# A change to a kernel

A Trainium2 kernel in raw Bass. Each change is traced through the code before it is run; then its result is given, and at the end why.

## The inputs

From the reference program:

~~~python
D_MODEL = 1024
BATCH = 1
SEQ = 512
DEPTH = 1
DEC_BATCH = 8
DEC_SEQ = 4
PAST_LEN = 1024
PAGE_SIZE = 128
HEAD_DIM = 64
MIX_WIDTH = D_MODEL
ATTN_HEADS = 8
KV_HEADS = 2
GROUP = ATTN_HEADS // KV_HEADS
ATTN_WIDTH = ATTN_HEADS * HEAD_DIM
KV_WIDTH = KV_HEADS * HEAD_DIM
N_BRANCH = 3
BLOCK_CMP = 32
STRIDE_CMP = 16
CMP_RATIO = BLOCK_CMP // STRIDE_CMP
CMP_HIDDEN = 2 * HEAD_DIM
SEL_BLOCK = 64
TOP_BLOCKS = 16
WINDOW = 512
Q_BLOCK = 128
POOL_WIDTH = MIX_WIDTH - ATTN_WIDTH
POOL_WINDOWS = (2, 4, 8, 16)
POOL_GROUPS = len(POOL_WINDOWS)
POOL_GROUP_WIDTH = POOL_WIDTH // POOL_GROUPS
POOL_MAX = max(POOL_WINDOWS)
POOL_STATE = POOL_MAX - 1
IN_COLS = ATTN_WIDTH + 2 * N_BRANCH * KV_WIDTH + N_BRANCH * ATTN_HEADS + POOL_WIDTH
PEER_HEADS = 8
N_KEYS = 128
N_EXPERTS = N_KEYS * N_KEYS
D_KEY = 256
PEER_TOPK = 16
PEER_BLOCK = 128
ALIBI_MAX_BIAS = 8.0
RMS_EPS = 1e-6
NEG_INF = -1e30
FORCE_BONUS = 1e4
SCALE = HEAD_DIM ** -0.5
~~~

The reference program's inputs, by name, type and shape:

~~~text
x_prompt: float32 [1, 512, 1024]
x_sample: float32 [8, 4, 1024]
cache_cmp: float32 [1, 80, 128, 2, 2, 64]
cache_sel: float32 [1, 80, 128, 2, 2, 64]
cache_win: float32 [1, 8, 512, 2, 2, 64]
state_pool: float32 [1, 8, 15, 512]
page_table: int32 [8, 8]
norm1_g: float32 [1, 1024]
w_in: float32 [1, 1024, 1816]
q_norm_g: float32 [1, 64]
k_norm_g: float32 [1, 3, 64]
cmp_pos: float32 [1, 2, 32, 64]
cmp_w1: float32 [1, 2, 2048, 128]
cmp_w2: float32 [1, 2, 128, 64]
pool_w: float32 [1, 4, 128, 128]
pool_scale: float32 [1, 512]
w_out: float32 [1, 1024, 1024]
norm2_g: float32 [1, 1024]
peer_wq: float32 [1, 1024, 2048]
peer_subkeys: float32 [1, 8, 2, 128, 128]
expert_u: float32 [1, 16384, 1024]
expert_v: float32 [1, 16384, 1024]
~~~

## The kernel

This version passes the check below. Parts that the changes do not touch are left out, as marked.

~~~python
import numpy as np
from contextlib import ExitStack
import concourse.bass as bass
from concourse import mybir
F32 = mybir.dt.float32
F32R = mybir.dt.float32r
BF16 = mybir.dt.bfloat16
I32 = mybir.dt.int32
U32 = mybir.dt.uint32
ALU = mybir.AluOpType
ACT = mybir.ActivationFunctionType
AX = mybir.AxisListType
P = 128
# ... lines 14 to 18 left out
HALF = T // 2
# ... lines 20 to 32 left out
PH, NKEY, TOPK = 8, 128, 16
# ... lines 34 to 41 left out
NQR = 32
ND = T - P - NQR
NR = P + NQR
FULL = ND // P
TB = 8
NKEEP = 16
NGRP = ND // TB
NCHUNK = ND // 32
LATE = ("c_ident", "c_mean_d", "c_eps", "c_iota")
RING_OUT = NZT
RING_Q = RING_OUT + KC
RING_U = RING_Q + 2 * PH
def constants():
# ... lines 55 to 67 left out
    c["c_slope"] = np.broadcast_to(slope.T.reshape(1, NH), (P, NH))
# ... lines 69 to 88 left out
    c["c_blk"] = np.broadcast_to(np.arange(NBLK)[None, :], (P, NBLK))
    cnt = np.stack([w / np.minimum(np.arange(16) + 1, w) for w in POOLW])
    c["c_pool_fix"] = np.broadcast_to(cnt.reshape(1, 64), (P, 64))
    c["c_eps"] = np.full((P, 1), EPS)
    c["c_iota"] = np.broadcast_to(np.arange(P)[None, :], (P, P))
# ... lines 94 to 100 left out
def memory(nc, ctx):
    sb = lambda n, s, d=F32: ctx.enter_context(nc.sbuf_tensor("sb_" + n, s, d))
    sem = lambda n: ctx.enter_context(nc.semaphore(n))
    return sb, sem
def project(nc, g):
    with ExitStack() as ctx:
        sb, sem = memory(nc, ctx)
# ... lines 108 to 110 left out
        at = {x: i for i, x in enumerate(ITEMS)}
# ... lines 112 to 140 left out
        first_in, head_in, cw_in, pool_in, rows_in = map(sem, ("first_in", "head_in", "cmp_w_in", "pool_w_in", "rows_in"))
        x_in = [sem(f"x_in{k}") for k in range(4)]
        xg_ready, sq_ready, sq_used, std_ready = map(sem, ("xg_ready", "sq_ready", "sq_used", "std_ready"))
        item_mm, item_out, mix_out = map(sem, ("item_mm", "item_out", "mix_out"))
        hsq, hms, hstd_ready, hn = map(sem, ("head_sq", "head_ms", "head_std", "head_normed"))
        cmp_mm, cmp_act, cmp_dve, turn_mm, turn_out = map(sem, ("cmp_mm", "cmp_act", "cmp_dve", "turn_mm", "gates_out"))
# ... lines 147 to 150 left out
        filled, chain, diffed = map(sem, ("u_filled", "u_chain", "u_diffed"))
        block = ctx.enter_context(nc.Block())
        @block.sync
        def _(sp):
            for d, s in ((norm1[:, :], "norm1"), (g.c["c_mean_d"][:, :], "c_mean_d"), (g.c["c_eps"][:, :], "c_eps")):
                sp.dma_start(d, g.a[s]).then_inc(first_in, 16)
            for k in range(4):
                sp.dma_start(g.xT[:, 2 * k:2 * k + 2, :], g.a["xT"][:, 2 * k:2 * k + 2, :]).then_inc(x_in[k], 16)
                if k in (1, 2):
                    t = k - 1
                    sp.dma_start(g.ring[t][:, :], g.a["w_in"][TILES[t]]).then_inc(g.ring_in[t], 16)
            sp.dma_start(g.ring[2][:, :], g.a["w_in"][TILES[2]]).then_inc(g.ring_in[2], 16)
# ... lines 163 to 176 left out
            for t in range(3, RING_OUT + 2):
                sp.wait_ge(item_mm, at[TILES[t - 3]] + 1)
                w = g.a["w_in"][TILES[t]] if t < RING_OUT else g.a["w_out"][t - RING_OUT]
                sp.dma_start(g.ring[t % 3][:, :], w).then_inc(g.ring_in[t % 3], 16)
# ... lines 181 to 202 left out
        def _(pe):
            pe.wait_ge(first_in, 48)
            def item(i):
                x = ITEMS[i]
                b = 2 * (i % 2)
                if i >= 2:
                    if str(ITEMS[i - 2]).startswith("mix"):
                        pe.wait_ge(mix_out, i - 1 - at["mix0"])
                    else:
                        pe.wait_ge(item_out, sum(not str(y).startswith("mix") for y in ITEMS[:i - 1]))
# ... lines 213 to 223 left out
                else:
                    t = TILES.index(x)
                    pe.wait_ge(g.ring_in[t % 3], 16 * (t // 3) + 16)
                    for h in range(2):
                        for k in range(KC):
                            last = nc.tensor.matmul(bank(g, b + h)[:, 0:HALF], g.ring[t % 3][:, k * P:(k + 1) * P], xg[:, k, h * HALF:(h + 1) * HALF],
# ... lines 230 to 247 left out
            for k in range(KC):
# ... lines 249 to 253 left out
                for h in range(2):
                    last = nc.tensor.matmul(bank(g, h)[:, 0:HALF], g.ring[0][:, k * P:(k + 1) * P], xg[:, k, h * HALF:(h + 1) * HALF],
                                            start=(k == 0), stop=(k == KC - 1))
            last.then_inc(item_mm, 1)
            for i in range(1, len(ITEMS)):
# ... lines 259 to 304 left out
                if i == 18:
# ... lines 306 to 308 left out
                    for n, tile in enumerate((7, 9)):
# ... lines 310 to 377 left out
        def _(dve):
# ... lines 379 to 383 left out
            def out(x):
# ... lines 385 to 387 left out
                for h in range(2):
                    cols = slice(h * HALF, (h + 1) * HALF)
                    if x == "gates":
                        last = nc.vector.tensor_tensor(zg[0:24, cols], bank(g, b + h)[0:24, 0:HALF], rstd[0:24, cols], ALU.mult)
                    else:
                        last = nc.vector.tensor_tensor(g.zT[:, x, cols], bank(g, b + h)[:, 0:HALF], rstd[:, cols], ALU.mult)
# ... lines 394 to 401 left out
            def pool_group(k):
# ... lines 403 to 416 left out
                nc.vector.scalar_tensor_tensor(out=diff[:, k, 0:SEQ], in0=src[:, PST:NW], scalar=1.0 / POOLW[k], in1=ext[:, k, PST:NW],
                                               op0=ALU.mult, op1=ALU.subtract)
                nc.vector.scalar_tensor_tensor(out=diff[:, k, SEQ:T].rearrange("p (b n) -> p b n", b=DB), in0=exts(src)[:, :, PST:SW_],
                                               scalar=1.0 / POOLW[k], in1=exts(ext[:, k])[:, :, PST:SW_], op0=ALU.mult, op1=ALU.subtract).then_inc(diffed, 1)
# ... lines 421 to 473 left out
def attend(nc, g):
    with ExitStack() as ctx:
        sb, sem = memory(nc, ctx)
# ... lines 477 to 496 left out
        h0 = g.ring[1][:, :].rearrange("p (k b n) -> p k b n", k=4, b=EB)
# ... lines 498 to 513 left out
        sel_mm, win_mm, sel_max, win_max, biased, exps, diags, turned, t_act, t_dve, o_mm, o_out = map(sem, (
            "sel_mm", "win_mm", "sel_max", "win_max", "biased", "exps", "diags", "turned", "t_act", "t_dve", "o_mm", "o_out"))
        c_mm, c_sub, c_exp, c_wt, c_turn, c_out, chain = map(sem, ("c_mm", "c_sub", "c_exp", "c_wt", "c_turn", "c_out", "chain"))
        page_in = [sem(f"page_in{e}") for e in range(2)]
        k_in, v_in = [sem(f"cache_k_in{b}") for b in range(2)], [sem(f"cache_v_in{b}") for b in range(2)]
        sub_mm, a_ready, summed, gelu, kv_mm, ksq, kms, kstd, kn, v_out = map(sem, (
            "sub_mm", "a_ready", "summed", "gelu", "kv_mm", "ksq", "kms", "kstd", "kn", "vc_out"))
        zeroed, qbd_ready, s1_mm, s1_out, s2_mm, s_bias, s_exp, p_norm, imp_mm, s_bias_sel, s_exp_sel, s_diags, s_turn, s_t_act, s_t_dve, so_mm, so_out = map(sem, (
# ... lines 522 to 527 left out
        cmp_at = {("mm", max(8 * j - 5, 0)): j for j in range(GRP)}
# ... lines 529 to 563 left out
        def _(pe):
            def scores(u):
                j, qt, gg = UNITS[u]
                half = slice(gg * HD, (gg + 1) * HD)
# ... lines 568 to 585 left out
            def values(u):
                j, qt, gg = UNITS[u]
                half = slice(gg * HD, (gg + 1) * HD)
                r = slice(32 * qt, 32 * qt + NCMP_P)
# ... lines 590 to 601 left out
            def cmp_scores(j):
                if j:
                    pe.wait_ge(c_out, j)
                for gg in range(KVH):
                    half = slice(gg * HD, (gg + 1) * HD)
# ... lines 607 to 672 left out
            def row_turn(bt, part):
                if part == 0:
# ... lines 675 to 678 left out
                for k in range(8 * part, min(8 * part + 8, 15)):
# ... lines 680 to 682 left out
            def row_values(bt):
# ... lines 684 to 686 left out
                for b in range(BPT):
                    cols = slice(32 * b, 32 * b + 32)
                    vals = [vs[:, b, k] for k in range(8)] + [vw[:, b, k] for k in range(4)] + \
                        [g.v_sel[0:ST, 4], g.v_win[0:ST, 4], g.vc_s[0:NCMP_S, bt * BPT + b]]
                    for k, v in enumerate(vals):
                        last = nc.tensor.matmul(bank(g, 6)[:, cols], v, pt_[0:PIECES[k][2], k, cols], start=(k == 0), stop=(k == 14))
                last.then_inc(so_mm, 1)
            pe.wait_ge(g.rest_in, rest)
            for s in slots:
                if ("mm", s) in cmp_at:
                    cmp_scores(cmp_at["mm", s])
# ... lines 698 to 708 left out
                for bt, b in enumerate(ROW_SLOTS):
# ... lines 710 to 726 left out
        def _(act):
# ... lines 728 to 743 left out
            def put_out(u):
                j, qt, gg = UNITS[u]
                half = slice(gg * HD, (gg + 1) * HD)
# ... lines 747 to 756 left out
            for s in slots:
# ... lines 758 to 778 left out
                for bt, b in enumerate(ROW_SLOTS):
# ... lines 780 to 786 left out
                    if s in (b + 5, b + 6):
                        part = s - b - 5
                        act.wait_ge(s_turn, 2 * bt + part + 1)
                        nc.scalar.activation(pt_[:, 8 * part:8 * part + 4], bank(g, 6).rearrange("p (k n) -> p k n", k=4), ACT.Copy).then_inc(s_t_act, 1)
# ... lines 791 to 799 left out
        def _(dve):
# ... lines 801 to 805 left out
            def maxima(u):
# ... lines 807 to 812 left out
                for br, mm, done in ((0, sel_mm, sel_max), (1, win_mm, win_max)):
                    dve.wait_ge(mm, u + 1)
# ... lines 815 to 841 left out
            def cmp_maxima(j):
# ... lines 843 to 847 left out
                link(nc.vector.tensor_tensor(by_head(x), by_head(bank(g, 5)[:, 0:256].rearrange("p (x n) -> p x n", n=32)[:, :, 0:NCMP_P]),
                                             g.c["c_cmp_p"][:, :].rearrange("p (q n) -> p q n", q=QT)[:, None].broadcast_to([P, 2, QT, NCMP_P]), ALU.add))
                link(nc.vector.tensor_reduce(out=mxc[:, :], in_=x, axis=AX.X, op=ALU.max))
                nc.vector.tensor_tensor(x, x, mxc[:, :, None].broadcast_to([P, 8, NCMP_P]), ALU.subtract).then_inc(c_sub, 1)
            def cmp_weights(j):
# ... lines 853 to 858 left out
                link(nc.vector.tensor_tensor(w, w, g.c["c_row_valid"][:, None, :].broadcast_to([P, 2, QT]), ALU.mult))
                nc.vector.tensor_tensor(x, x, wc[:, :, None].broadcast_to([P, 8, NCMP_P]), ALU.mult).then_inc(c_wt, 1)
# ... lines 861 to 893 left out
            def rows_dropped(bt):
# ... lines 895 to 900 left out
                link(nc.vector.scalar_tensor_tensor(out=pen[:, 1:NBLK - 1], in0=imp[:, 1:NBLK - 1], scalar=drop[:, 0:1], in1=g.c["c_blk"][:, 1:NBLK - 1],
                                                    op0=ALU.is_equal, op1=ALU.mult))
                link(nc.vector.tensor_reduce(out=drop[:, 1:2], in_=pen[:, 1:NBLK - 1], axis=AX.X, op=ALU.max))
                link(nc.vector.tensor_scalar(pen[:, :], g.c["c_blk"][:, :], drop[:, 1:2], NEG, ALU.is_equal, ALU.mult))
                sv = ss[:, 0:PAST].rearrange("p (k x) -> p k x", x=SELB)
                link(nc.vector.tensor_tensor(sv, sv, pen[:, :, None].broadcast_to([P, NBLK, SELB]), ALU.add))
# ... lines 907 to 915 left out
            def rows_turned(bt, part):
                dve.wait_ge(s_turn, 2 * bt + part + 1)
                if part == 0:
# ... lines 919 to 922 left out
            def rows_out(bt):
                dve.wait_ge(so_mm, bt + 1)
                for gg in range(KVH):
                    half = slice(gg * HD, (gg + 1) * HD)
# ... lines 927 to 934 left out
            for s in slots:
                if ("mm", s) in cmp_at:
                    cmp_maxima(cmp_at["mm", s])
# ... lines 938 to 945 left out
                if s == 3:
                    dve.wait_ge(zeroed, 1)
                    for gg in range(KVH):
                        half = slice(gg * HD, (gg + 1) * HD)
# ... lines 950 to 957 left out
                for bt, b in enumerate(ROW_SLOTS):
# ... lines 959 to 972 left out
def output_and_queries(nc, g):
    with ExitStack() as ctx:
        sb, sem = memory(nc, ctx)
# ... lines 976 to 983 left out
        n_in, k_in = sem("n2_in"), sem("keys_in")
        tile_mm, h_added, hg_ready, q_out = map(sem, ("tile_mm", "h_added", "hg_ready", "q_out"))
        sq_ready, sq_used, std_ready, rstd_ready, xn_ready, hi_ready = map(sem, (
            "sq2_ready", "sq2_used", "std2_ready", "rstd2_ready", "xn2_ready", "hi_ready"))
        s_mm, s_act, s_dve, y_mm, y_out, x_mm, h_stored, chain, x4_ready = map(sem, (
# ... lines 989 to 994 left out
        def _(sp):
            sp.dma_start(norm2[:, :], g.a["norm2"]).then_inc(n_in, 16)
            for t in range(RING_OUT + 2, RING_U + 3):
# ... lines 998 to 1005 left out
                sp.dma_start(g.ring[t % 3][:, :], w).then_inc(g.ring_in[t % 3], 16)
# ... lines 1007 to 1012 left out
        def _(pe):
            def weights(t):
                pe.wait_ge(g.ring_in[t % 3], 16 * (t // 3) + 16)
                return g.ring[t % 3]
# ... lines 1017 to 1068 left out
            last.then_inc(y_mm, 1)
            for i in range(1, NQ):
                project(i)
                if i == 1:
# ... lines 1073 to 1077 left out
                    last.then_inc(y_mm, 1)
# ... lines 1079 to 1093 left out
        def _(pool):
            for n, (x, done) in enumerate(((g.xT, h_added), (xn, xn_ready))):
# ... lines 1096 to 1100 left out
        def _(dve):
# ... lines 1102 to 1128 left out
            for i in range(NQ):
# ... lines 1130 to 1134 left out
                if 2 <= i <= KC + 1:
                    dve.wait_ge(hi_ready, i - 1)
                    dve.wait_ge(xn_ready, i - 1)
                    nc.vector.tensor_tensor(g.x_lo[:, i - 2], xn[:, i - 2, 0:ND], g.x_hi[:, i - 2], ALU.subtract)
# ... lines 1139 to 1146 left out
        def _(act):
# ... lines 1148 to 1154 left out
            act.wait_ge(y_mm, 1)
            nc.scalar.activation(g.rows_y[:, :], bank(g, 6, 2), ACT.Copy).then_inc(y_out, 1)
            act.wait_ge(y_mm, 2)
# ... lines 1158 to 1177 left out
def rows_done(v):
    if v < NKEY:
        return max(0, v - 4) * NR // (NKEY - 5)
    return NR + min(NR, max(0, v - NKEY - 1) * NR // 118)
def row_order():
    n = list(range(P, NR)) + list(range(P))
    return [("u", i) for i in range(NR)] + [("v", i) for i in n]
def choices(nc, g, link):
# ... lines 1186 to 1188 left out
    def best(S, rows):
# ... lines 1190 to 1192 left out
        for n, k in enumerate(rows):
# ... lines 1194 to 1196 left out
        for n, k in enumerate(rows):
            last = nc.vector.max(out=sv[:, k, 8:16], in_=rest[:, n])
        link(last)
        for n, k in enumerate(rows):
            last = nc.vector.max_index(out=si[:, k, 8:16], in_max=sv[:, k, 8:16], in_values=rest[:, n])
        link(last)
    def pairs(heads):
        v = sv[:, :, :].rearrange("p (h c) k -> p h c k", c=2)
        for h in heads:
            first, second = v[:, h, 0], v[:, h, 1]
            nc.vector.tensor_tensor(cand[:, h, 0:64].rearrange("p (a b) -> p a b", a=4), first[:, 0:4, None].broadcast_to([P, 4, TOPK]),
                                    second[:, None, :].broadcast_to([P, 4, TOPK]), ALU.add)
            last = nc.vector.tensor_tensor(cand[:, h, 64:NCAND].rearrange("p (a b) -> p a b", a=12), first[:, 4:TOPK, None].broadcast_to([P, 12, 4]),
                                           second[:, None, 0:4].broadcast_to([P, 12, 4]), ALU.add)
        link(last)
    def best_pairs(heads):
        for h in heads:
            last = nc.vector.max(out=cv[:, h, 0:8], in_=cand[:, h])
        link(last)
        for n, h in enumerate(heads):
            nc.vector.max_index(out=ci[:, h, 0:8], in_max=cv[:, h, 0:8], in_values=cand[:, h])
            last = nc.vector.match_replace(out=crest[:, n], in_to_replace=cv[:, h, 0:8], in_values=cand[:, h], imm_value=-3e38)
        link(last)
        for n, h in enumerate(heads):
            last = nc.vector.max(out=cv[:, h, 8:16], in_=crest[:, n])
        link(last)
        for n, h in enumerate(heads):
            last = nc.vector.max_index(out=ci[:, h, 8:16], in_max=cv[:, h, 8:16], in_values=crest[:, n])
        link(last)
    return best, pairs, best_pairs
def experts(nc, g):
    with ExitStack() as ctx:
        sb, sem = memory(nc, ctx)
        NU = NKEY
        NV = 2 * NU
        NHC = 2 * PH
        NRAW, NROW, NGB, NHS = 3, 4, 2, 8
        ring = lambda v: g.ring[(RING_U + v) % NRAW]
        loaded = lambda v: (g.ring_in[(RING_U + v) % NRAW], 16 * ((RING_U + v) // NRAW) + 16)
        v_order = list(range(NU - NKEEP, NU)) + list(range(NU - NKEEP))
        AHEAD = 6
        PIECES = [(0, 3), (3, 6), (6, 8), (8, 10), (10, 12)]
        whi = [sb(f"w_hi{k}", [P, KC * P], F32R) for k in range(2)]
        wlo = [sb(f"w_lo{k}", [P, KC * P], F32R) for k in range(2)]
        hid = [sb(f"hid{k}", [P, ND]) for k in range(3)]
        row = [g.Sr[:, k * D:(k + 1) * D] for k in range(2)] + [sb(f"expert_row{k}", [P, D]) for k in range(NROW - 2)]
        kept = [g.Sall[:, k * ND:(k + 1) * ND] for k in range(NKEEP)]
        sv, si, cand, cv, ci = g.sv, g.si, g.cand, g.cv, g.ci
        sif = sb("sif", [P, NHC, TOPK])
        parts = cand[:, :, :].rearrange("p h k -> p (h k)")[:, 0:4 * PH * TOPK].bitcast(U32).rearrange("p (x n) -> p x n", x=4)
        partf = sb("cand_partf", [P, 4, PH * TOPK])
        ab = sb("cand_ab", [P, 2, PH * TOPK])
        hot = sb("hot", [P, PH * TOPK, TOPK])
        cf = [hot[:, :, :].rearrange("p a b -> p (a b)")[:, k * ND:(k + 1) * ND] for k in range(2)]
        slot = sb("slot", [P, 3, PH * TOPK])
        cexp = sb("cexp", [P, PH, TOPK])
        sm = sb("sm", [P, PH])
        ri = sb("ri", [P, PH])
        slotT = sb("slotT", [P, 3, ND])
        oh = [sb(f"one_hot{k}", [P, 2, TB, P]) for k in range(2)]
        chi = [g.x_lo[:, k] for k in range(2)]
        clo = [g.x_lo[:, 2 + k] for k in range(2)]
        gst = [sb(f"g_stage{k}", [P, NKEY, 32]) for k in range(2)]
        gates = [x[:, :, :].rearrange("p i t -> p (i t)")[:, 0:GE * ND].rearrange("p (c n) -> p c n", c=NCHUNK) for x in gst]
        row_e = sb("row_expert", [P, NR], I32)
        row_g = sb("row_gate", [P, NR])
        dots = sb("row_dots", [P, NR])
        quad_y = g.rows_x
        moved = [g.quad_x[0:NQR, :]] + [oh[k][0:NQR].rearrange("p a t n -> p (a t n)")[:, 0:D] for k in range(2)]
        MOVE_AT, SUM_AT, KEEP_AT = NKEY + 30, NKEY + 33, NKEY + 36
        hid_out = [sem(f"hid_out{k}") for k in range(3)]
        hid_in = [sem(f"hid_in{k}") for k in range(NHS)]
        gates_in = [sem(f"gates_in{k}") for k in range(NGB)]
        row_in = [sem(f"row_in{k}") for k in range(NROW)]
        stored = [sem("g_stored0"), sem("g_stored1")]
        w_hi, w_lo, mm, gelu, gated, c_h, c_l = map(sem, ("w_hi_done", "w_lo_done", "unit_mm", "gelu", "gated", "c_hi_done", "c_lo_done"))
# ... lines 1273 to 1279 stand in the diff
        group_at = {group_unit(n): n for n in range(NGRP)}
        turn_at = [dense_step_unit(STEPS * t + STEPS - 1) for t in range(FULL)]
        exp_at = [2, 7] + [dense_step_unit(STEPS * t + STEPS - 2) for t in range(FULL)]
        order = row_order()
        used = {x: j + 1 for j, x in enumerate(order)}
        dots_at = [next(v for v in range(NV) if rows_done(v) >= used[("u", 8 * q + 7)]) for q in range(NR // 8)]
        @block.sync
        def _(sp):
            def store(u):
                sp.wait_ge(gelu, u + 1)
                sp.dma_start(g.a["hid_dense"][u], hid[u % 3][:, :]).then_inc(hid_out[u % 3], 16)
            def load_gates(n, piece):
                if piece == 0 and n < NGB:
                    sp.wait_ge(stored[0], 16 * ((NCHUNK + 1) // 2))
                    sp.wait_ge(stored[1], 16 * (NCHUNK // 2))
                elif piece == 0:
                    sp.wait_ge(gated, GE * (n - NGB + 1))
                at = GE * 32 * (v_order[GE * n] // GE)
                cs = slice(*PIECES[piece])
                sp.dma_start(gates[n % NGB][:, cs], g.a["gates_dense"].rearrange("c p n -> p c n")[:, cs, at:at + GE * 32]).then_inc(gates_in[n % NGB], 16)
            def load_hidden(i):
                u = v_order[i]
                sp.wait_ge(gated, i - NHS + 1)
                sp.wait_ge(hid_out[u % 3], 16 * (u // 3 + 1))
                sp.dma_start(kept[i % NKEEP], g.a["hid_dense"][u]).then_inc(hid_in[i % NHS], 16)
            for v in range(NV):
                if v == NU - 1:
                    for piece in range(len(PIECES)):
                        load_gates(0, piece)
# ... lines 1309 to 1315 stand in the diff
                    store(v - 4)
                if NKEEP <= v - NU + AHEAD < NU:
                    load_hidden(v - NU + AHEAD)
                if v == NU:
                    sp.wait_ge(row_used, NR)
                    sp.dma_start(quad_y[:, :], g.a["quad_h"]).then_inc(quad_in, 16)
                if v == MOVE_AT:
                    sp.wait_ge(row_used, NR + NQR)
                    for q in range(1, 4):
                        sp.dma_start(moved[q - 1], quad_y[NQR * q:NQR * (q + 1), :]).then_inc(quad_moved, 16)
                if v == KEEP_AT:
                    sp.wait_ge(quad_added, 3)
                    sp.dma_start(g.a["out_quads"], quad_y[0:NQR, :]).then_inc(y_out, 16)
            sp.wait_ge(row_used, 2 * NR)
            sp.dma_start(g.a["out_rows"], g.rows_y[:, :]).then_inc(y_out, 16)
            for m in range(KC):
                sp.wait_ge(y_add, m + 1)
                sp.dma_start(g.a["out_y"][:, m], g.xT[:, m, 0:ND]).then_inc(y_out, 16)
            for k in range(3):
                sp.wait_ge(hid_out[k], 16 * ((NU - NKEEP - k + 2) // 3))
# ... lines 1336 to 1351 stand in the diff
                act.wait_ge(*loaded(v))
                if v >= 2:
                    act.wait_ge(mm, v - 1)
                nc.scalar.activation(whi[v % 2][:, :], ring(v)[:, :], ACT.Copy).then_inc(w_hi, 1)
                if v >= NU:
                    u = v - NU
                    act.wait_ge(gated, u + 1)
                    if u == 0:
                        act.wait_ge(mm, NU)
                    nc.scalar.activation(chi[u % 2], cf[u % 2], ACT.Copy).then_inc(c_h, 1)
            def evacuate(u):
                act.wait_ge(mm, u + 1)
                if u >= NU - NKEEP:
                    nc.scalar.activation(kept[u - NU + NKEEP], bank(g, u % 2)[:, 0:ND], ACT.Gelu_apprx_tanh).then_inc(gelu, 1)
                    return
                if u >= 3:
                    act.wait_ge(hid_out[u % 3], 16 * (u // 3))
                nc.scalar.activation(hid[u % 3][:, :], bank(g, u % 2)[:, 0:ND], ACT.Gelu_apprx_tanh).then_inc(gelu, 1)
            def turn(t):
                act.wait_ge(tr_mm, t + 1)
                nc.scalar.activation(slotT[:, :, t * P:t * P + P], bank(g, 6)[:, 0:3 * P].rearrange("p (k n) -> p k n", k=3), ACT.Copy).then_inc(tr_out, 1)
            def weigh(n):
                act.wait_ge(masks, n + 1)
                act.wait_ge(tr_out, n * TB // P + 1)
                for t in range(TB):
                    last = nc.scalar.activation(oh[n % 2][:, 1, t], oh[n % 2][:, 1, t], ACT.Copy, scale=slotT[:, 2, TB * n + t:TB * n + t + 1])
                last.then_inc(hots, 1)
            def spread(n):
                c = n // 4
                act.wait_ge(g_mm, n + 1)
                if c >= 2 and n % 4 == 0:
                    act.wait_ge(stored[c % 2], 16 * (c // 2))
                for b in range(2):
                    at = TB * (n % 4) + 4 * b
                    last = nc.scalar.activation(gst[c % 2][:, :, at:at + 4], bank(g, 2 + 2 * (n % 2) + b).rearrange("p (t i) -> p i t", t=4), ACT.Copy)
                last.then_inc(g_out, 1)
                if n % 4 == 3:
                    act.wait_ge(g_out, n + 1)
                    act.dma_start(g.a["gates_dense"][c], gst[c % 2][:, :, :].rearrange("p i t -> p (i t)")).then_inc(stored[c % 2], 16)
            prepare_weights(0)
            for v in range(NV):
                if v + 1 < NV:
                    prepare_weights(v + 1)
                if 1 <= v <= NU:
                    evacuate(v - 1)
                if v in exp_at:
                    act.wait_ge(e_in, exp_at.index(v) + 1)
                    nc.scalar.activation(cexp[:, :, :], cexp[:, :, :], ACT.Exp).then_inc(e_out, 1)
                if v - 2 in turn_at:
                    turn(turn_at.index(v - 2))
                if v - 3 in group_at:
                    spread(group_at[v - 3])
                if v - 1 in group_at:
                    weigh(group_at[v - 1])
                for q in range(NR // 8):
                    if dots_at[q] == v - 1:
                        act.wait_ge(row_used, used[("u", 8 * q + 7)])
                        nc.scalar.activation(dots[:, 8 * q:8 * q + 8], dots[:, 8 * q:8 * q + 8], ACT.Gelu_apprx_tanh).then_inc(dots_act, 1)
        @block.vector
        def _(dve):
            at = [0]
            def link(ins):
                at[0] += 1
                ins.then_inc(ch, 1)
                dve.wait_ge(ch, at[0])
            def prepare_weights(v):
                if v >= NU:
                    u = v - NU
                    if u < NKEEP:
                        dve.wait_ge(gelu, v_order[u] + 1)
                    else:
                        dve.wait_ge(hid_in[u % NHS], 16 * ((u - NKEEP) // NHS) + 16)
                    dve.wait_ge(gates_in[u // GE % NGB], 16 * len(PIECES) * (u // (GE * NGB) + 1))
                    dve.wait_ge(mm, v - 1)
                    if u >= 2:
                        dve.wait_ge(c_l, u - 1)
# ... lines 1428 to 1437 stand in the diff
            best, pairs, best_pairs = choices(nc, g, link)
            def places(nh):
                n = nh * TOPK
                nc.vector.tensor_tensor(cexp[:, 0:nh], cv[:, 0:nh], cv[:, 0:nh, 0:1].broadcast_to([P, nh, TOPK]), ALU.subtract).then_inc(e_in, 1)
                flat = ci[:, 0:nh].rearrange("p h k -> p (h k)")
                nc.vector.tensor_scalar(parts[:, 0, 0:n], flat, 4, None, ALU.logical_shift_right)
                nc.vector.tensor_scalar(parts[:, 1, 0:n], flat, 2, None, ALU.logical_shift_right)
                nc.vector.tensor_scalar(parts[:, 2, 0:n], flat, 12, None, ALU.bitwise_and)
                nc.vector.tensor_scalar(parts[:, 3, 0:n], flat, 3, None, ALU.bitwise_and)
                link(nc.vector.tensor_copy(sif[:, 0:2 * nh], si[:, 0:2 * nh]))
                link(nc.vector.tensor_copy(partf[:, :, 0:n], parts[:, :, 0:n]))
                nc.vector.scalar_tensor_tensor(out=ab[:, 0, 0:n], in0=partf[:, 1, 0:n], scalar=-12.0, in1=partf[:, 0, 0:n], op0=ALU.add, op1=ALU.max)
                link(nc.vector.scalar_tensor_tensor(out=ab[:, 1, 0:n], in0=partf[:, 0, 0:n], scalar=4.0, in1=partf[:, 2, 0:n], op0=ALU.is_lt, op1=ALU.mult))
                link(nc.vector.tensor_tensor(ab[:, 1, 0:n], ab[:, 1, 0:n], partf[:, 3, 0:n], ALU.add))
            def look_up(c, nh):
                n = nh * TOPK
                link(nc.vector.tensor_tensor(hot[:, 0:n], ab[:, c, 0:n, None].broadcast_to([P, n, TOPK]),
                                             g.c["c_iota"][:, None, 0:TOPK].broadcast_to([P, n, TOPK]), ALU.is_equal))
                sf = sif[:, 0:2 * nh].rearrange("p (h c) k -> p h c k", c=2)[:, :, c]
                hv = hot[:, 0:n].rearrange("p (h k) r -> p h k r", h=nh)
                link(nc.vector.tensor_tensor(hv, hv, sf[:, :, None, :].broadcast_to([P, nh, TOPK, TOPK]), ALU.mult))
                link(nc.vector.tensor_reduce(out=slot[:, c, 0:n], in_=hot[:, 0:n], axis=AX.X, op=ALU.add))
            def weigh(out, nh, tile):
                dve.wait_ge(e_out, tile + 1)
                link(nc.vector.tensor_reduce(out=sm[:, 0:nh], in_=cexp[:, 0:nh], axis=AX.X, op=ALU.add))
                link(nc.vector.reciprocal(ri[:, 0:nh], sm[:, 0:nh]))
                return nc.vector.tensor_tensor(out.rearrange("p (h k) -> p h k", h=nh), cexp[:, 0:nh], ri[:, 0:nh, None].broadcast_to([P, nh, TOPK]), ALU.mult)
            def dense_step(d):
                tile, step = divmod(d, STEPS)
                S = g.S[:, tile].rearrange("p (i n) -> p i n", n=NKEY)
                if step < 8:
                    best(S, (2 * step, 2 * step + 1))
                elif step == 8:
                    pairs(range(PH))
                    best_pairs((0,))
                elif step == 9:
                    best_pairs((1, 2, 3))
                elif step == 10:
                    best_pairs((4, 5))
                elif step == 11:
                    best_pairs((6, 7))
                    places(PH)
                elif step == 12:
                    if tile:
                        dve.wait_ge(tr_mm, tile)
                    look_up(0, PH)
                elif step == 13:
                    look_up(1, PH)
                else:
                    weigh(slot[:, 2], PH, tile + 2).then_inc(tr_ready, 1)
            def to_rows(first, nh, which):
                n = nh * TOPK
                link(weigh(row_g[:, first:first + n], nh, which))
                link(nc.vector.scalar_tensor_tensor(out=ab[:, 0, 0:n], in0=slot[:, 0, 0:n], scalar=float(NKEY), in1=slot[:, 1, 0:n], op0=ALU.mult, op1=ALU.add))
                nc.vector.tensor_copy(row_e[:, first:first + n], ab[:, 0, 0:n]).then_inc(row_ready, 1)
            def rows_step(step):
                Sr, Sq = (x.rearrange("p (i n) -> p i n", n=NKEY) for x in (g.Sr, g.Sp))
                if step == 0:
                    best(Sr, (NHC - 2, NHC - 1))
                elif step == 1:
                    pairs((PH - 1,))
                    best_pairs((PH - 1,))
                    places(PH)
                elif step == 2:
                    look_up(0, PH)
                elif step == 3:
                    look_up(1, PH)
                    to_rows(0, PH, 0)
                elif step == 4:
                    best(Sq, (0, 1))
                elif step == 5:
                    best(Sq, (2, 3))
                    pairs((0, 1))
                elif step == 6:
                    best_pairs((0, 1))
                    places(2)
                else:
                    look_up(0, 2)
                    look_up(1, 2)
                    to_rows(P, 2, 1)
            def one_hots(n):
                dve.wait_ge(tr_out, n * TB // P + 1)
                if n >= 2:
                    dve.wait_ge(g_mm, n - 1)
                cols = slice(TB * n, TB * n + TB)
                iota = g.c["c_iota"][:, None, :].broadcast_to([P, TB, P])
                idx = lambda k: slotT[:, k, cols][:, :, None].broadcast_to([P, TB, P])
                nc.vector.tensor_tensor(oh[n % 2][:, 0], iota, idx(0), ALU.is_equal)
                nc.vector.tensor_tensor(oh[n % 2][:, 1], iota, idx(1), ALU.is_equal).then_inc(masks, 1)
            def take_row(j):
                part, n = order[j]
                x = row[j % NROW][:, :]
                dve.wait_ge(row_in[j % NROW], 16 * (j // NROW) + 16)
                if part == "u":
                    nc.vector.tensor_tensor_reduce(out=x, in0=x, in1=(g.rows_x if n < P else g.quad_x)[:, :], scale=1.0, scalar=0.0,
                                                   op0=ALU.mult, op1=ALU.add, accum_out=dots[:, n:n + 1]).then_inc(row_used, 1)
                    return
                if n % 8 == 0:
                    dve.wait_ge(dots_act, n // 8 + 1)
                    link(nc.vector.tensor_tensor(row_g[:, n:n + 8], row_g[:, n:n + 8], dots[:, n:n + 8], ALU.mult))
                y = g.rows_y if n < P else quad_y
                if n == P:
                    dve.wait_ge(quad_in, 16)
                elif n:
                    dve.wait_ge(row_used, used[("v", n - 1)])
                nc.vector.scalar_tensor_tensor(out=y[:, :], in0=x, scalar=row_g[:, n:n + 1], in1=y[:, :],
                                               op0=ALU.mult, op1=ALU.add).then_inc(row_used, 1)
            def add_quads():
                dve.wait_ge(quad_moved, 48)
                for q in range(3):
                    if q:
                        dve.wait_ge(quad_added, q)
                    nc.vector.tensor_tensor(quad_y[0:NQR, :], quad_y[0:NQR, :], moved[q], ALU.add).then_inc(quad_added, 1)
            prepare_weights(0)
            for v in range(NV):
                if v + 1 < NV:
                    prepare_weights(v + 1)
                if v < 8:
                    rows_step(v)
                if v == SUM_AT:
                    add_quads()
                if v in dense_at:
                    dense_step(dense_at[v])
                if v in group_at:
                    one_hots(group_at[v])
                for j in range(rows_done(v - 1), rows_done(v)):
                    take_row(j)
            for m in range(KC):
                dve.wait_ge(y_mm, m + 1)
                nc.vector.tensor_tensor(g.xT[:, m, 0:ND], g.xT[:, m, 0:ND], bank(g, m)[:, 0:ND], ALU.add).then_inc(y_add, 1)
        @block.tensor
        def _(pe):
            def u_unit(u):
                pe.wait_ge(w_hi, u + 1)
                if u >= 2:
                    pe.wait_ge(gelu, u - 1)
                out, hi, lo = bank(g, u % 2)[:, 0:ND], whi[u % 2], wlo[u % 2]
# ... lines 1575 to 1581 stand in the diff
            def v_unit(u):
                v = NU + u
                hi, lo = whi[v % 2], wlo[v % 2]
                out = lambda m: bank(g, m)[:, 0:ND]
                pe.wait_ge(w_hi, v + 1)
                pe.wait_ge(c_h, u + 1)
                if u == 0:
                    pe.wait_ge(gelu, NU)
# ... lines 1590 to 1596 stand in the diff
                        nc.tensor.matmul(out(m), hi[:, cols], chi[u % 2], start=False, stop=False)
                        nc.tensor.matmul(out(m), hi[:, cols], clo[u % 2], start=False, stop=False)
                        nc.tensor.matmul(out(m), lo[:, cols], chi[u % 2], start=False, stop=True).then_inc(y_mm, 1)
# ... lines 1600 to 1606 stand in the diff
                for m in range(KC):
                    last = nc.tensor.matmul(out(m), hi[:, m * P:(m + 1) * P], clo[u % 2], start=False, stop=False)
                last.then_inc(mm, 1)
            def turn(t):
                pe.wait_ge(tr_ready, t + 1)
                if t:
                    pe.wait_ge(tr_out, t)
                for k in range(3):
                    last = nc.tensor.transpose(bank(g, 6)[:, k * P:(k + 1) * P], slot[:, k], g.c["c_ident"][:, :])
                last.then_inc(tr_mm, 1)
            def outer(n):
                pe.wait_ge(hots, n + 1)
                if n >= 2:
                    pe.wait_ge(g_out, n - 1)
                for t in range(TB):
                    last = nc.tensor.matmul(bank(g, 2 + 2 * (n % 2) + t // 4)[:, (t % 4) * P:(t % 4 + 1) * P], oh[n % 2][:, 1, t], oh[n % 2][:, 0, t],
                                            start=True, stop=True)
                last.then_inc(g_mm, 1)
            for v in range(NV):
                if v < NU:
                    u_unit(v)
                else:
                    v_unit(v - NU)
                if v - 1 in turn_at:
                    turn(turn_at.index(v - 1))
                if v - 2 in group_at:
                    outer(group_at[v - 2])
OUTS = {
    "out_kv": ((P, 6, T), F32), "out_u": ((P, 4, PST + ST), F32),
    "out_win_past": ((DB, (WIN - DS) * 2 * P), F32), "out_pool_past": ((DB, (PST - DS) * 512), F32),
    "out_y": ((P, KC, ND), F32), "out_rows": ((P, D), F32), "out_quads": ((NQR, D), F32),
}
def prepare(inputs):
    f = lambda x: np.ascontiguousarray(np.asarray(x))
    i = {k: np.asarray(v) for k, v in inputs.items()}
    a = dict(constants())
    x = np.concatenate([i["x_prompt"].reshape(SEQ, D), i["x_sample"].reshape(ST, D)], 0)
    a["xT"] = f(x.T.reshape(KC, P, T).transpose(1, 0, 2))
    a["norm1"] = f(i["norm1_g"][0].reshape(KC, P).T)
    a["norm2"] = f(i["norm2_g"][0].reshape(KC, P).T)
    q, k = i["q_norm_g"][0], i["k_norm_g"][0]
    a["head_gains"] = f(np.stack([np.tile(v, 2) for v in (q, k[0], k[1], k[2])], 1))
    w = i["w_in"][0]
    wq = w[:, :512].reshape(D, KVH, GRP, HD).transpose(0, 2, 1, 3).reshape(D, 512)
    cols = np.concatenate([wq, w[:, 512:1280], w[:, 1304:1816]], 1)
    a["w_in"] = f(cols.reshape(KC, P, NZT, P).transpose(2, 1, 0, 3).reshape(NZT, P, KC * P))
    a["w_gate"] = f(w[:, 1280:1304].reshape(KC, P, 24).transpose(1, 0, 2))
    w1 = i["cmp_w1"][0].reshape(2, 2, 2, 8, HD, 128)
    a["cmp_w1"] = f(w1.transpose(2, 4, 0, 1, 3, 5).reshape(P, -1))
    a["cmp_w2"] = f(i["cmp_w2"][0].transpose(1, 0, 2).reshape(P, -1))
    pos = i["cmp_pos"][0].reshape(2, 2, 2, 8, HD)
    a["cmp_pos"] = f(pos.transpose(2, 4, 0, 1, 3).reshape(P, -1))
    cc = i["cache_cmp"][0].reshape(NPHYS, 8, 2, 8, 2, 2, HD)
    a["cache_cmp"] = f(cc.transpose(0, 2, 6, 4, 5, 3, 1).reshape(NPHYS, P, -1))
    cs = i["cache_sel"][0]
    a["cache_sel_k"] = f(cs[:, :, 0].reshape(NPHYS, PAGE, P).transpose(0, 2, 1))
    a["cache_sel_v"] = f(cs[:, :, 1].reshape(NPHYS, PAGE, P))
    cw = i["cache_win"][0]
    a["cache_win_k"] = f(cw[:, :, 0].reshape(DB, WIN, P).transpose(0, 2, 1))
    a["cache_win_v"] = f(cw[:, :, 1].reshape(DB, 4, P, P).transpose(0, 2, 1, 3))
    a["cache_win_kept"] = f(cw[:, DS:].reshape(DB, -1))
    a["state_pool_kept"] = f(i["state_pool"][0][:, DS:].reshape(DB, -1))
    a["state_pool_t"] = f(i["state_pool"][0].reshape(DB, PST, 4, P).transpose(3, 2, 0, 1))
    a["page_table"] = f(i["page_table"].reshape(1, -1))
    a["pool_w"] = f(i["pool_w"][0].transpose(1, 0, 2))
# ... lines 1672 to 1682 left out
def build(nc, a):
    with ExitStack() as ctx:
        sb, sem = memory(nc, ctx)
# ... lines 1686 to 1691 left out
        g.ring = [sb(f"ring{k}", [P, KC * P]) for k in range(3)]
        g.ring_in = [sem(f"ring_in{k}") for k in range(3)]
        g.rest_in, g.z_stored, g.kept, g.y_out = map(sem, ("rest_in", "z_stored", "cache_kept", "y_stored"))
# ... lines 1695 to 1750 left out
~~~

## The check

Each version is built for the chip and then run in the instruction-level simulator with its race detector on. The run must end, and the outputs must be finite and agree with the reference within bounds. A version can fail by a data race, a semaphore race, a deadlock, NaN or inf, wrong values, a read of memory that it has not written, or a refusal by the build. The simulator fills memory that was never written with NaN and refuses most reads of bytes that still belong to an earlier tile.

## Change 1, to the kernel above

~~~diff
--- before.py
+++ after.py
@@ -1273,7 +1273,11 @@
         ch, tr_ready, tr_mm, tr_out, e_in, e_out = map(sem, ("r_chain", "tr_ready", "r_tr_mm", "r_tr_out", "r_e_in", "r_e_out"))
         masks, hots, g_mm, g_out = map(sem, ("masks", "hots", "g_mm", "g_out"))
         row_ready, row_used, dots_act, quad_in, quad_moved, quad_added = map(sem, ("row_ready", "row_used", "dots_act", "quad_in", "quad_moved", "quad_added"))
-        y_mm, y_add = map(sem, ("y_mm", "y_add"))
+        y_mm, y_add, w_lo_pool = map(sem, ("y_mm", "y_add", "w_lo_by_pool"))
+        by_pool = lambda v: v < NU and v % 2 == 1
+        def low_part(v):
+            n = sum(by_pool(x) for x in range(v + 1))
+            return (w_lo_pool, n) if by_pool(v) else (w_lo, v + 1 - n)
         y_out = g.y_out
         block = ctx.enter_context(nc.Block())
         dense_at = {dense_step_unit(d): d for d in range(FULL * STEPS)}
@@ -1309,7 +1313,7 @@
                 if NU <= v < NV - GE and 2 <= v % GE < 2 + len(PIECES):
                     load_gates((v - NU) // GE + 1, v % GE - 2)
                 if v >= NRAW:
-                    sp.wait_ge(w_lo, v - NRAW + 1)
+                    sp.wait_ge(*low_part(v - NRAW))
                     w = g.a["expert_u"][v] if v < NU else g.a["expert_v"][P * v_order[v - NU]:P * v_order[v - NU] + P]
                     sp.dma_start(ring(v)[:, :], w).then_inc(loaded(v)[0], 16)
                 if 4 <= v < NU - NKEEP + 4:
@@ -1336,16 +1340,29 @@
             sp.wait_ge(y_out, 16 * (KC + 2))
         @block.gpsimd
         def _(pool):
-            pool.wait_ge(row_ready, 1)
-            for j, (part, n) in enumerate(order):
+            def subtract(v):
+                pool.wait_ge(w_hi, v + 1)
+                if v >= 2:
+                    pool.wait_ge(mm, v - 1)
+                pool.tensor_tensor(wlo[v % 2][:, :], ring(v)[:, :], whi[v % 2][:, :], ALU.subtract).then_inc(w_lo_pool, 1)
+            def fetch(j):
+                part, n = order[j]
+                if j == 0:
+                    pool.wait_ge(row_ready, 1)
+                if j == P:
+                    pool.wait_ge(row_ready, 2)
                 if j >= NROW:
                     pool.wait_ge(row_used, j - NROW + 1)
-                if j == P:
-                    pool.wait_ge(row_ready, 2)
                 table = g.a["expert_u_rows"] if part == "u" else g.a["expert_v"]
                 pool.indirect_dma_start(out=row[j % NROW][:, :], out_offset=None, in_=table,
                                         in_offset=bass.IndirectOffsetOnAxis(ap=row_e[:, n:n + 1], axis=0),
                                         bounds_check=NKEY * NKEY - 1).then_inc(row_in[j % NROW], 16)
+            asked = lambda v: min(2 * NR, rows_done(v) + NROW - 1) if rows_done(v) else 0
+            for v in range(NV):
+                if v + 1 < NV and by_pool(v + 1):
+                    subtract(v + 1)
+                for j in range(asked(v - 1) if v else 0, asked(v)):
+                    fetch(j)
         @block.scalar
         def _(act):
             def prepare_weights(v):
@@ -1428,10 +1445,11 @@
                     k = u % GE
                     tok = lambda x: x.rearrange("p (c t) -> p c t", t=32)
                     nc.vector.tensor_tensor(tok(cf[u % 2]), tok(kept[u % NKEEP]), gates[u // GE % NGB][:, :, 32 * k:32 * k + 32], ALU.mult).then_inc(gated, 1)
-                dve.wait_ge(w_hi, v + 1)
-                if v >= 2:
-                    dve.wait_ge(mm, v - 1)
-                nc.vector.tensor_tensor(wlo[v % 2][:, :], ring(v)[:, :], whi[v % 2][:, :], ALU.subtract).then_inc(w_lo, 1)
+                if not by_pool(v):
+                    dve.wait_ge(w_hi, v + 1)
+                    if v >= 2:
+                        dve.wait_ge(mm, v - 1)
+                    nc.vector.tensor_tensor(wlo[v % 2][:, :], ring(v)[:, :], whi[v % 2][:, :], ALU.subtract).then_inc(w_lo, 1)
                 if v >= NU:
                     dve.wait_ge(c_h, u + 1)
                     nc.vector.tensor_tensor(clo[u % 2], cf[u % 2], chi[u % 2], ALU.subtract).then_inc(c_l, 1)
@@ -1575,7 +1593,7 @@
                 for c in range(KC):
                     nc.tensor.matmul(out, hi[:, c * P:(c + 1) * P], g.x_hi[:, c], start=(c == 0), stop=False)
                     nc.tensor.matmul(out, hi[:, c * P:(c + 1) * P], g.x_lo[:, c], start=False, stop=False)
-                pe.wait_ge(w_lo, u + 1)
+                pe.wait_ge(*low_part(u))
                 for c in range(KC):
                     last = nc.tensor.matmul(out, lo[:, c * P:(c + 1) * P], g.x_hi[:, c], start=False, stop=(c == KC - 1))
                 last.then_inc(mm, 1)
@@ -1590,7 +1608,7 @@
                     pe.wait_ge(g_out, NGRP)
                     pe.wait_ge(tr_out, FULL)
                 if u == NU - 1:
-                    pe.wait_ge(w_lo, v + 1)
+                    pe.wait_ge(*low_part(v))
                     pe.wait_ge(c_l, u + 1)
                     for m in range(KC):
                         cols = slice(m * P, (m + 1) * P)
@@ -1600,7 +1618,7 @@
                     return
                 for m in range(KC):
                     nc.tensor.matmul(out(m), hi[:, m * P:(m + 1) * P], chi[u % 2], start=(u == 0), stop=False)
-                pe.wait_ge(w_lo, v + 1)
+                pe.wait_ge(*low_part(v))
                 for m in range(KC):
                     nc.tensor.matmul(out(m), lo[:, m * P:(m + 1) * P], chi[u % 2], start=False, stop=False)
                 pe.wait_ge(c_l, u + 1)
~~~

### Trace

**Step 1. The hunks in order.**
- Names: new semaphore `w_lo_pool`, predicate `by_pool(v)` (odd v below `NU` = 128), and `low_part(v)`, which returns a semaphore and a count.
- SP: the wait before each `ring(v)` load becomes `low_part(v - NRAW)`.
- Pool: the flat row loop becomes `subtract` (reads `ring(v)` and `whi[1]`, writes `wlo[1]`) plus `fetch(j)`, paced by `asked(v)` over `NV` = 256 trips.
- DVE: the `wlo` subtraction and its two waits are skipped for odd v below 128.
- PE: three waits on `w_lo` become `low_part`.

**Step 2. Do the counts name the right increment?** For v=0, n=0, giving `(w_lo, 1)`. For v=1, n=1, giving `(w_lo_pool, 1)`. For v=2, `(w_lo, 2)`, and DVE's second increment is indeed v=2. For v=63, n=32, and Pool has made 32 increments for 1, 3, ..., 63. For v=126, n=63, giving `(w_lo, 64)`; evens 0 to 126 are 64. For v=127, `(w_lo_pool, 64)`. For v=128, n=64, giving `(w_lo, 65)`, DVE's next increment. For v=255, `(w_lo, 192)`, which is 64+128. Each semaphore is raised by one engine, so no wait can be met by a foreign increment. All three PE uses and the SP use go through the function.

**Step 3. Can SP overwrite a raw tile still being read?** Loading v=4 reuses the slot of v=1 and waits for `w_lo_pool` 1. That increment follows Pool's read of `ring(1)`, and Pool first waited for `w_hi` 2, which follows ACT's read. Loading v=130 waits for `low_part(127)`, Pool's 64th. Every reader of the replaced slot is covered. ACT's wait on `ring_in` also precedes the next increment by this same chain.

**Step 4. Are `whi[1]` and `wlo[1]` guarded?** Pool at v=3 waits `mm` 2, so unit 1 has finished with `wlo[1]`. ACT at v=3 waits `mm` 2 before replacing `whi[1]`; unit 1 could finish only after `pe.wait_ge(*low_part(1))`, so Pool's read is over. At the handover, DVE v=129 writes `wlo[1]` after `mm` 128. Unit 127 completed only after Pool's last subtraction. Pool's first write, v=1, has just `w_hi` 2, and no earlier user of `wlo[1]` stands in this block.

**Step 5. Does `fetch` request every row, once?** `rows_done(5)` = 160//123 = 1, so `asked(5)` = 4 and rows 0 to 3 go out. `rows_done(66)` = 62*160//123 = 80, so `asked(66)` = 83. `rows_done(127)` = 160, `asked` = 163; v=128 and 129 leave 163. At v=130, `rows_done` is 161 and `asked` 164. At v=247, 160+160 = 320, and `asked` is capped at 2*160 = 320. The ranges abut and rise monotonically, so all 320 rows are fetched exactly once in order.

**Step 6. Can Pool's row waits starve the units?** In trip v the largest j is `rows_done(v)+2`, whose wait is `row_used >= rows_done(v)-1`, met within DVE trip v. PE unit w, odd, needs Pool trip w-1's subtraction, which stands ahead of that trip's fetches. It therefore depends on fetches of trip w-2 and on DVE trip w-2. Before the change unit w needed DVE's `prepare_weights(w)` in trip w-1, likewise behind all of DVE trip w-2. So PE acquires no later dependence.

In the other direction, DVE trip v needs rows below `rows_done(v)`, which Pool asks for no later than its trip v. Pool must first do at most `subtract(v+1)`, needing `mm` v and `w_hi` v+2. Unit v-1 depends on DVE no later than trip v-2 plus its preparation, and ACT v+1 needs the slot of v-2. Neither needs DVE's rows of trip v. ACT in trip v also waits for `dots_at[q] == v - 1`, DVE rows of trip v-1, which follow Pool trip v-1. No cycle closes.

**Step 7. The start.** Can the first fetch block needed subtractions? It sits in trip 5 and needs `row_ready` 1, from `rows_step(3)`. That step needs `e_out` 1, produced in ACT trip 2. ACT trip 2 needs `mm` 2, so units 0 and 1, so Pool trip 0. For `row_ready` 2, `rows_step(7)` needs ACT trip 7: `mm` 7, where unit 5 is Pool trip 4. Row 128 is asked for near trip 101. Both are earlier than their consumers.

**Step 8. Row buffers.** `row[0]` and `row[1]` are views of `g.Sr`. The first fetch still waits for `row_ready` 1, after `best(Sr, ...)` in step 0 and its links. Later, `row_used >= j-3` says the occupant of slot j%4 was consumed. The order of the two waits at j=128 makes no difference.

**Step 9. What relied on DVE's removed waits?** DVE may now run one trip further ahead on odd units. `one_hots` has `tr_out` and `g_mm`; `look_up(0)` has `tr_mm`; `weigh` has `e_out`. Each carries its own wait. The `kept` writes by ACT over `g.Sall` begin at unit 112. Unit 112 is even, so its `low_part` still comes from DVE trip 111, behind every dense step of trip 110 or earlier; an odd unit inherits the previous even one through PE order. The formula of `dense_step_unit` is left out, so the last dense trip cannot be computed. `group_at` must consume the last tile before unit 128, which places its scores' reads earlier. From v=128 DVE's waits are untouched, so `chi`, `clo` and `cf` reuse keep their cover.

**Step 10. Is the operation legal on Pool?** All operands are SBUF, [128, 1024], equal 4-byte widths, starting at the same partition; no PSUM is touched. The Trainium skill's "GPSIMD Engine Reference" describes TENSOR_TENSOR on this engine with each core on its own 16 partitions, computing fp32. The output keeps F32R type, as PE requires for `lo`. Whether the builder refuses an F32R operand on Pool is not stated by the skill. Consecutive subtractions do not read each other's output, so the inter-core staleness warning does not bite. Port sharing with DVE costs time only.

**Step 11. Weighing.** No fault was found in counts, reuse or progress. The riskiest new access is Pool's read and write around `whi[1]`/`wlo[1]`, closed by `pool.wait_ge(mm, v - 1)` together with `pe.wait_ge(*low_part(u))`. Residual doubt lies in F32R on Pool and the hidden dense schedule. The forecast is a pass.

Verdict before the run: it passes the check (chance of passing: 88 in 100).

### Result

The version passed the check. It also gave the right result on a Trainium2 chip.

## Why change 1 passed

A near version was refused by the build:

~~~text
AssertionError: tensor_tensor on nc.gpsimd: is_equal with in0 dt.float32, in1 dt.float32 and out dt.float32 has no Pool-engine datapath: with a floating-point out the Pool engine runs only pow, or add, subtract and mult on floating-point inputs (neuron-cc: NCC_IBIR766 "the Pool engine only supports pow/add/subtract/mult for float TensorTensor", or NCC_IXCG966 / NCC_IXCG083 when in0 is a 32- or 64-bit integer); use nc.vector.tensor_tensor
  line 1733, in build: experts(nc, g)
  line 1337, in experts: @block.gpsimd
  line 1363, in _: one_hots(group_at[v])
  line 1346, in one_hots: pool.tensor_tensor(oh[n % 2][:, 0], iota, idx(0), ALU.is_equal)
~~~

From that version to this one (the hunks that bear on the fault; 6 others are left out):

~~~diff
--- before.py
+++ after.py
@@ -1337,13 +1341,9 @@
         @block.gpsimd
         def _(pool):
-            def one_hots(n):
-                pool.wait_ge(tr_out, n * TB // P + 1)
-                if n >= 2:
-                    pool.wait_ge(g_mm, n - 1)
-                cols = slice(TB * n, TB * n + TB)
-                iota = g.c["c_iota"][:, None, :].broadcast_to([P, TB, P])
-                idx = lambda k: slotT[:, k, cols][:, :, None].broadcast_to([P, TB, P])
-                pool.tensor_tensor(oh[n % 2][:, 0], iota, idx(0), ALU.is_equal)
-                pool.tensor_tensor(oh[n % 2][:, 1], iota, idx(1), ALU.is_equal).then_inc(masks, 1)
+            def subtract(v):
+                pool.wait_ge(w_hi, v + 1)
+                if v >= 2:
+                    pool.wait_ge(mm, v - 1)
+                pool.tensor_tensor(wlo[v % 2][:, :], ring(v)[:, :], whi[v % 2][:, :], ALU.subtract).then_inc(w_lo_pool, 1)
             def fetch(j):
                 part, n = order[j]
@@ -1358,8 +1358,8 @@
                                         in_offset=bass.IndirectOffsetOnAxis(ap=row_e[:, n:n + 1], axis=0),
                                         bounds_check=NKEY * NKEY - 1).then_inc(row_in[j % NROW], 16)
-            asked = lambda v: min(2 * NR, rows_done(v + 1) + NROW - 1)
+            asked = lambda v: min(2 * NR, rows_done(v) + NROW - 1) if rows_done(v) else 0
             for v in range(NV):
-                if v in group_at:
-                    one_hots(group_at[v])
+                if v + 1 < NV and by_pool(v + 1):
+                    subtract(v + 1)
                 for j in range(asked(v - 1) if v else 0, asked(v)):
                     fetch(j)
@@ -1533,4 +1534,13 @@
                     look_up(1, 2)
                     to_rows(P, 2, 1)
+            def one_hots(n):
+                dve.wait_ge(tr_out, n * TB // P + 1)
+                if n >= 2:
+                    dve.wait_ge(g_mm, n - 1)
+                cols = slice(TB * n, TB * n + TB)
+                iota = g.c["c_iota"][:, None, :].broadcast_to([P, TB, P])
+                idx = lambda k: slotT[:, k, cols][:, :, None].broadcast_to([P, TB, P])
+                nc.vector.tensor_tensor(oh[n % 2][:, 0], iota, idx(0), ALU.is_equal)
+                nc.vector.tensor_tensor(oh[n % 2][:, 1], iota, idx(1), ALU.is_equal).then_inc(masks, 1)
             def take_row(j):
                 part, n = order[j]
@@ -1567,4 +1577,6 @@
                 if v in dense_at:
                     dense_step(dense_at[v])
+                if v in group_at:
+                    one_hots(group_at[v])
                 for j in range(rows_done(v - 1), rows_done(v)):
                     take_row(j)
~~~

The change puts a new compute instruction on Pool, and the build is the first place it could have broken. The message gives the deciding rule: with a floating-point out, Pool's `tensor_tensor` runs only pow, or add, subtract and mult on floating-point inputs. The near version issued `pool.tensor_tensor(oh[n % 2][:, 0], iota, idx(0), ALU.is_equal)` and was refused. This version moves `one_hots` back to `nc.vector` and gives Pool only `ALU.subtract` on `wlo`, `ring` and `whi`, all in SBUF.

Past the build, the split count was the next risk. `low_part` names the engine's own semaphore and count: v=127 gives `(w_lo_pool, 64)` and v=128 gives `(w_lo, 65)`. SP and all three PE waits use it. `wlo` reuse is held by `pool.wait_ge(mm, v - 1)`.

Progress is held by issuing `subtract(v + 1)` ahead of the trip's fetches, with `asked` limited to `rows_done(v) + NROW - 1`. The largest fetch of trip v then waits for `row_used` of `rows_done(v) - 1`, which DVE trip v reaches. These semaphore points follow from the code; the near version never ran, so its message shows nothing about them.

The trace in hindsight. The forecast was right. Steps 2 to 6 decided progress and reuse; recounting gives the same values, including `asked(66)` = 83, `asked(127)` = 163, `asked(130)` = 164 and row 128 first asked for in trip 101. Step 10 checked memory and shape but not which ALU operations Pool accepts. Its open doubt, an F32R operand on Pool, is settled by the accepted build and the right result on the chip. Step 9 rested on the left-out `dense_step_unit` and `group_unit` for the last reads of scores before `kept` is written; the pass is consistent with it but prints no schedule.

To carry over. When elementwise work moves from VectorE to Pool, check the ALU operation against what Pool accepts for those dtypes. Where one producer's semaphore is split between two engines, recount each engine's increments at every wait, including the handover.
